# A change to a kernel

A Trainium2 kernel in raw Bass. Each change is traced through the code before it is run; then its result is given, and at the end why.

## The inputs

From the reference program:

~~~python
D_MODEL = 1024
BATCH = 1
SEQ = 256
DEPTH = 2
PLE_DIM = 256
N_HEADS = 16
HEAD_DIM = 64
ATT_DIM = N_HEADS * HEAD_DIM
NSA_KV_HEADS = 4
NSA_KV_DIM = NSA_KV_HEADS * HEAD_DIM
CMP_BLOCK = 32
CMP_STRIDE = 16
CMP_HIDDEN = 256
SEL_BLOCK = 64
SEL_TOPN = 16
WINDOW = 512
NSA_Q_BLOCK = 64
NSA_PROJ = ATT_DIM + 6 * NSA_KV_DIM + 3 * N_HEADS
MOBA_KV_HEADS = 4
MOBA_KV_DIM = MOBA_KV_HEADS * HEAD_DIM
MOBA_BLOCK = 256
MOBA_TOPK = 3
MOBA_Q_BLOCK = 16
N_GROUPS = 4
EXPERTS_PER_GROUP = 8
N_EXPERTS = N_GROUPS * EXPERTS_PER_GROUP
TOPK_IN_GROUP = 2
D_EXPERT = 128
NORM_EPS = 1e-6
FORCED_SCORE = 1e9
DEPTH_2 = 1
D_MIX = D_MODEL
D_POOL = D_MIX // 2
D_ATTN = D_MIX - D_POOL
POOL_WINDOWS = (2, 4, 8, 16)
N_POOL_GROUPS = len(POOL_WINDOWS)
POOL_GROUP_DIM = D_POOL // N_POOL_GROUPS
N_HEADS_2 = D_ATTN // HEAD_DIM
DILATION_PAIRS = ((128, 1), (512, 4), (2048, 16))
Q_BLOCK = 128
D_PROJ_IN = D_POOL + 3 * D_ATTN
D_FF = 2816
N_MOD = 9
EPS = 1e-6
_drawn_inputs = setup_inputs
def setup_inputs(seed=0):
    out = dict(first_inputs(seed))
    for name, value in second_inputs(seed + 1).items():
        if name != "x":
            out[name + "_2"] = value
    return out
def setup_inputs(seed=0):
    import zlib
    import numpy as np
    out = dict(_drawn_inputs(seed))
    spreads = {}
    factors = {'ln_ple': 2.721,
     'a_ck_pos': 4.009,
     'k_norm_shared': 3.111,
     'b_q_norm': 2.934,
     'moe_b_expert': 3.181,
     'b_ada_2': 4.014,
     'g_ffn1_2': 8.0,
     'g_mix_2': 6.733,
     'pool_scale_2': 8.0,
     'g_ffn2_2': 8.0}
    for name, (base, spread) in spreads.items():
        noise = np.random.default_rng([zlib.crc32(name.encode()), seed]).standard_normal(out[name].shape)
        drawn = base * np.exp(spread * noise) if base else spread * noise
        out[name] = jnp.asarray(drawn.astype(out[name].dtype))
    for name, factor in factors.items():
        out[name] = (out[name] * factor).astype(out[name].dtype)
    return out
~~~

## The kernel

This version passes the check below. Parts that the changes do not touch are left out, as marked.

~~~python
import collections
import math
from contextlib import ExitStack
import numpy as np
import concourse.bass as bass
from concourse import mybir
ALU = mybir.AluOpType
ACT = mybir.ActivationFunctionType
F32 = mybir.dt.float32
F32R = mybir.dt.float32r
AX = mybir.AxisListType.X
P = 128
D = 1024
TT = 2
# ... lines 15 to 25 left out
    at = 0
# ... lines 27 to 39 left out
    def up(self, name, *labels, by=1):
        self.count[name] += by
        for label in labels:
            self.value[label] = (self.handles[name], self.count[name])
        return self.handles[name]
    def restart(self):
        self.count, self.dry = {n: 0 for n in self.handles}, False
    def at(self, *label):
        if self.dry:
            return self.value.get(label, (self.handles["full"], 1))
        return self.value[label]
# ... lines 51 to 79 left out
def plan_stream(w):
# ... lines 81 to 137 left out
    chunks, loads, first = [], [], {}
# ... lines 139 to 150 left out
def program(nc, d, out, plan, first_chunk):
    with ExitStack() as ctx:
        def sb(name, shape, dt=F32):
            return ctx.enter_context(nc.sbuf_tensor(name, shape, dt))
        def ap(t, at, n, parts=P):
            return t[0:parts, at:at + n]
# ... lines 157 to 159 left out
        H = sb("H", [P, TT, D])
        XN = sb("XN", [P, TT, D])
# ... lines 162 to 165 left out
        TT_ = sb("TT", [P, 768], F32R)
        GI = sb("GI", [1, 2], mybir.dt.int32)
        AR = sb("AR", [P, 11008])
# ... lines 169 to 173 left out
        S = sb("S", [P, 640])
        iota = sb("iota", [P, 8])
        C = sb("C", [P, NCOL])
        epsc = sb("epsc", [P, 1])
# ... lines 178 to 193 left out
        names += ["x0", "x1", "gain", "cols", "kr", "ct", "pl", "br", "lm", "wp", "ag", "gf", "out00", "out01", "out10", "out11"]
        names += ["full", "whi", "wlo", "xraw", "act", "xsplit", "dve", "hnew", "hpool", "pool"]
        G = Signals({n: ctx.enter_context(nc.semaphore("s_" + n)) for n in names})
        up, at = G.up, G.at
# ... lines 198 to 202 left out
        def rs(t):
            return S[:, 6 + t:7 + t]
        def tok(t):
            return slice(128 * t, 128 * t + 128)
        def half(hf):
            return slice(512 * hf, 512 * hf + 512)
        def heads(v):
            return v.rearrange("p (h e) -> p h e", e=64)
        def two(v):
            return v.rearrange("p (a n) -> p a n", a=2)
        XNF = XN[:, :, :].rearrange("p a n -> p (a n)")
        PB = [ap(AR, 768 * i, 768) for i in range(3)]
        PT = [ap(AR, 2304 + 384 * i, 384) for i in range(4)]
        SQ = two(ap(AR, 2304, 1024))
        QN = two(ap(AR, 3840, 2048))
        KV = two(ap(AR, 5888, 3072))
        KS = [v.rearrange("p (g n) -> p g n", g=8) for v in (HT[:, :, :, :].rearrange("p a b n -> p (a b n)"), KL[:, :])]
        GT = two(S[:, 64:160])
        KB = TT_[:, 0:120].rearrange("p (g a n) -> p g a n", g=4, a=2)
        KK = [XNF[:, 1024 * i:1024 * i + 1024].rearrange("p (g n) -> p g n", g=4) for i in range(2)]
        BL = [ap(AR, 1024 * i, 1024).rearrange("p (t n) -> p t n", t=16) for i in range(2)]
        FL = ap(AR, 3328, 256)
        HR = ap(AR, 3328, 480).rearrange("p (a g n) -> p a g n", a=2, g=4)
        HTS = [two(S[:, 176 + 120 * i:296 + 120 * i]) for i in range(2)]
        CS = XNF[:, 0:480].rearrange("p (a h n) -> p a h n", a=2, h=16)
        PCT = QN[0:120, 1, 0:512]
        kc, s60 = VBK[0:60, 0, 0:64], S[0:60, 476:477]
        cm = two(S[:, 542:574])
        ss = two(S[:, 160:176])
        ss2 = two(S[:, 160:168])
        qss = two(S[:, 510:542])
        Z = two(ap(AR, 3840, 4096))
        AG = XNF[:, 0:1536].rearrange("p (g n) -> p g n", g=4)
        WP = AR[:, 10496:11008].rearrange("p (g n) -> p g n", g=4)
# ... lines 237 to 246 left out
        def p_of(m, t):
            return two(PB[m % 3][:, 0:512] if t else PB[m % 3][:, 512:768])
        def stat(m):
            s = 12 + 12 * (m % 4)
            return two(S[:, s:s + 4]), two(S[:, s + 4:s + 8]), two(S[:, s + 8:s + 12])
# ... lines 252 to 258 left out
        SG = [ap(AR, 256 * i, 256) for i in range(2)]
        HID = ap(AR, 512, 1024).rearrange("p (j a n) -> p j a n", j=2, a=2)
        ACC = [ap(AR, at_, 1024) for at_ in (9984, 9984, 1536, 2560, 1536, 2560, 1536, 9216, 2560)]
        XSH, XSL = (v[:, :].rearrange("p (t n) -> p t n", t=8) for v in (XHT, XLT))
        GAR = two(TT_[:, :])
# ... lines 264 to 267 left out
        YH, YL = KL[:, 0:1024], KL[:, 1024:2048]
        R = ap(AR, 6144, 1600)
        PL = ap(AR, 7744, 512)
        BR = AR[0:1, 6144:7168]
# ... lines 272 to 277 stand in the diff
        def rows_of(name, t, k):
            return H[:, t, k:D:8] if name == "mix0" else H[:, t, 128 * k:128 * k + 128]
        def by_group(t, hf):
            return H[:, t, half(hf)].rearrange("p (k n) -> p k n", k=4)
# ... lines 282 to 288 left out
        for name, n in (("L", 36), ("mg", 1), ("sg", 1), ("gx", 4), ("og", 4), ("g_eq", 4), ("g_t", 4), ("g_m", 1), ("sel", 32), ("x", 8),
# ... lines 290 to 292 left out
            v = two(R[:, at_:at_ + 2 * n])
# ... lines 294 to 301 left out
        for stage in ("ffn1", "ffn2"):
            for j in range(12):
                ada_due[stage, j] = [q // 4 for q in ada_quarters(stage, j - 1) if q % 4 == 3] if j else []
        POOLED = {"ffn1": (1,), "o2": (1,), "ffn2": ()}
        SHIFTED, WHOLE = ("ffn1", "mix2", "ffn2"), ("mix0", "nsa", "moba", "mixer")
        def h_labels(stage):
            return [("h", stage, t, hf) for t in range(TT) for hf in range(2)]
        def tensor_program(e):
# ... lines 310 to 328 left out
            def weights(halved=False):
                k = split_no[next_chunk()]
                e.wait_ge(*(at("wlo half", k) if halved else at("wlo", k)))
# ... lines 332 to 338 left out
                e.matmul(o, ah, bh, start=start, stop=False)
                e.matmul(o, ah, bl, start=False, stop=False)
                return e.matmul(o, al, bh, start=False, stop=stop)
# ... lines 342 to 350 stand in the diff
            def turn_half(name, t, a, stage, by):
                e.wait_ge(*at("h", stage, t, a))
                b = bank("fm", name, t, a, by=by, of=(2 * t, 2 * t + 1))
                for u in range(4):
                    ins = e.transpose(b[:, tok(u)], H[:, t, 512 * a + 128 * u:512 * a + 128 * u + 128], ID)
                ins.then_inc(up("full", ("fm", name, t, a)))
            def turn_rows(name, js, ready, of=tuple(range(8))):
                banks = [bank("fm", name, j, by=[("xs", name, 2 * j + 1)], of=of) for j in js]
                for t in range(TT):
                    e.wait_ge(*at(*ready[t]))
# ... lines 361 to 376 left out
            def narrow_rows(name, n, by, of=tuple(range(8))):
                b = bank("rows", name, by=by, of=of)
                e.wait_ge(*at("nr", name))
                for t in range(TT):
                    ins = e.matmul(b[:, n * t:n * t + n], NR[0:2 * n, tok(t)], col(f"sum{n}", 0, n)[0:2 * n, :], start=True, stop=True)
# ... lines 382 to 420 left out
            def first_products(x, pair, part, label, between=None):
                c = []
                for t in range(TT):
                    for i in range(2):
# ... lines 425 to 428 left out
                        for u in range(4):
                            e.wait_ge(*at("xs", x, t, 4 * i + u))
                            if t == 0 and u == 0:
                                e.wait_ge(*(at("wlo half", k) if i and k in halves else at("wlo", k)))
# ... lines 433 to 447 left out
            first = {}
# ... lines 449 to 532 left out
            def ada_sum(part, of=tuple(range(8))):
                e.wait_ge(*at("ada", part))
                if part % 3 == 2:
                    for hf in range(2):
                        b = bank("ada", part, hf, by=[("gate", part, hf)], of=of)
                        e.matmul(b[:, :], ones[:, :], ACC[part][:, half(hf)], start=True, stop=True).then_inc(up("full", ("adasum", part, hf)))
# ... lines 539 to 630 left out
            def experts(l, stage):
# ... lines 632 to 661 left out
                def ranks():
                    og = RV["og"]
                    b = bank("rank", l, by=[("rk", l)], of=(2,))
                    e.wait_ge(*at("first", l, "og"))
# ... lines 666 to 735 left out
                def down(s):
                    x = STEPS[s - 1][0]
                    first, last = s in (1, 8, 16), s in (7, 15, 19)
# ... lines 739 to 837 left out
            def nsa():
# ... lines 839 to 923 left out
                def ready(i):
# ... lines 925 to 932 left out
            def moba():
# ... lines 934 to 941 left out
                def ready(i):
# ... lines 943 to 948 left out
            def mixer(stage):
                def project_z(c):
                    project(("z", c), "mix2", lambda t: [("z", c, t)])
                def pool_mean(g, of):
                    b = bank("pm", g, by=[("pm", g)], of=of)
                    e.matmul(b[:, 0:256], Z[:, 0, tok(g)], AG[:, g, 0:256], start=True, stop=False)
                    e.matmul(b[:, 128:256], Z[:, 1, tok(g)], AG[:, g, 256:384], start=False, stop=True).then_inc(up("full", ("pm_full", g)))
# ... lines 956 to 964 left out
                project(("z", 3), "mix2", lambda t: [("z", 3, t)], between=lambda: turn_heads("zq", Z[:, :, 512:1024], range(8), [("z", 1, 1)]))
# ... lines 966 to 982 left out
                def ready(i):
                    turned = [("lo", "zq", 2 * i), ("lo", "zk", 2 * i)] if i % 2 == 0 else []
                    return turned + ([("tl",), ("z", 3, 1)] if i == 0 else [])
                attention("mixer", mix_pairs, keys, 4, ready, {0: pool_first, 1: pool_second, 2: pool_third}, stage="o2")
# ... lines 987 to 997 left out
            gated("ffn1", 11, ffn_view, "ffn1", "mix2")
            mixer("ffn1")
            out_project("o2", "mixer", (7,), "ffn2")
            gated("ffn2", 11, ffn_view, "ffn2")
# ... lines 1002 to 1019 left out
        def scalar_program(e):
            chunks = Ahead()
            def split(ns):
                for n in ns:
# ... lines 1024 to 1027 left out
                    e.activation(wh[:, k % WBUF, :], ring[:, n % RING, :], ACT.Copy, scale=1.0).then_inc(up("whi", ("whi", k)))
# ... lines 1029 to 1031 left out
            def split_half(n, x, b):
# ... lines 1033 to 1038 left out
                e.activation(h, r, ACT.Copy, scale=1.0).then_inc(up("whi", ("whi", k) if x else ("whi half", k)))
            def warm(name):
                e.activation(S[:, 9:10], epsc[:, 0:1], ACT.Sqrt, scale=1.0).then_inc(up("act", ("warm", name)))
            def squares(name, t, ready, halves_=(0, 1)):
                for hf in halves_:
# ... lines 1044 to 1052 stand in the diff
                    squares(name, t, lambda hf: ready(t, hf))
                roots(name)
            def roots(name):
                e.wait_ge(*at("ms", name))
                e.activation(S[:, 4:6], S[:, 4:6], ACT.Sqrt, scale=1.0 / D, bias=epsc[:, 0:1]).then_inc(up("act", ("rms", name)))
            def high_all(name, gain, groups):
                for i in groups:
                    if i % 2 == 0:
                        e.wait_ge(*at("fm", name, i // 2))
                    e.activation(XH[:, i, :], ps("fm", name, i // 2)[:, 256 * (i % 2):256 * (i % 2) + 256], ACT.Copy,
                                 scale=gain[:, i:i + 1]).then_inc(up("xraw", ("xh", name, i)))
            def router_high(name, n, c):
                e.wait_ge(*at("land", c))
                e.activation(router(n, 0), ring[:, c % RING, 0:8 * n].rearrange("p (t n) -> p t n", t=8), ACT.Copy, scale=1.0).then_inc(up("act", ("rwh", name)))
            def narrow_out(name, n):
                e.wait_ge(*at("narrow", name))
                e.activation(NR[0:2 * n, :], ps("narrow", name)[0:2 * n, 0:256], ACT.Copy, scale=1.0).then_inc(up("act", ("nr", name)))
            def turned(name, t, i):
                if i % 4 == 0:
                    e.wait_ge(*at("fm", name, t, i // 4))
                return ps("fm", name, t, i // 4)[:, tok(i % 4)]
            def high_rows(name, t, gain, groups=range(8)):
                for i in groups:
                    src = turned(name, t, i)
                    e.activation(XH[:, i, tok(t)], src, ACT.Copy, scale=gain[:, i:i + 1]).then_inc(up("xraw", ("xh", name, t, i)))
            def shifted_rows(name, t, gain, bias, groups):
                for i in groups:
                    src = turned(name, t, i)
# ... lines 1081 to 1094 stand in the diff
                shifted_rows(name, 0, gain, bias, range(4))
            def end(name, stage, gain, bias):
                n, b = *chunks.due(AHEAD), 1 if name == "mix2" else 2
# ... lines 1098 to 1105 stand in the diff
                for j, n in by_pairs(heads):
                    e.wait_ge(*at("th", name, j))
                    for u in range(2):
                        r = slice(64 * u, 64 * u + 64)
                        src = ps("th", name, j)[r, 0:256 * n].rearrange("p (a n) -> p a n", a=n)
                        for p in (0, 64) if both else (64 * u,):
                            ins = e.activation(dst(j + u, n)[p:p + 64], src, ACT.Copy, scale=gain if isinstance(gain, float) else gain[r, :])
                    ins.then_inc(up("act", ("hi", name, j)))
            def root(v, *ready):
                e.wait_ge(*at(*ready))
                return e.activation(v, v, ACT.Sqrt, scale=1.0 / 64, bias=epsc[0:v.shape[0], 0:1])
            def attention(name, pairs, jo, hooks={}, splits=()):
                n = len(pairs)
                for i in range(n + 3):
                    if i < n:
# ... lines 1121 to 1123 left out
                        for t in (1, 0):
                            o, w = p_of(i, t), 256 if t else 128
                            src = two(ps("s", name, i, t)[:, 0:2 * w])
                            e.wait_ge(*at("mn", name, i, t))
                            for u in range(2):
                                ins = e.activation(o[:, u, :], src[:, u, :], ACT.Exp, scale=1.0, bias=mn[:, t, u:u + 1], accum_out=sm[:, t, u:u + 1])
# ... lines 1130 to 1132 left out
                    if 2 <= i < n + 2:
                        m = i - 2
                        for u in range(2):
# ... lines 1136 to 1138 left out
                            e.activation(PT[2 * (m % 2) + u], ps("tu", name, m, u)[:, 0:384], ACT.Copy, scale=1.0).then_inc(up("act", ("pt", name, m, u)))
                    if i >= 3:
                        if (i - 2) % BRANCHES[name] == 0:
                            j = pairs[i - 3][0][0] // 2
                            e.wait_ge(*at("o", name, j))
                            e.activation(XH[:, jo + j, :], ps("o", name, j)[:, 0:256], ACT.Copy, scale=1.0).then_inc(up("xraw", ("xh", name, j)))
                    if i in splits:
                        take()
            def ada_sums(stage, j):
                for part in ada_due[stage, j]:
                    if part % 3 == 2:
                        for hf in range(2):
                            e.wait_ge(*at("adasum", part, hf))
                            e.activation(GTB[:, part // 3 % 2, half(hf)], ps("ada", part, hf)[:, :], ACT.Copy,
                                         scale=1.0 if part == 5 else 0.5).then_inc(up("act", ("gate", part, hf)))
            def gated(name, n, l):
# ... lines 1155 to 1160 left out
                def turn_hidden(j):
# ... lines 1162 to 1164 left out
                    e.activation(HT[:, j % 2, 0, :], ps("tn", name, j)[:, :], ACT.Copy, scale=1.0).then_inc(up("act", ("hth", name, j)))
# ... lines 1166 to 1179 left out
            def moe(l, stage):
                def high_part(t, hf):
                    e.wait_ge(*at("h", stage, t, hf))
                    e.activation(HH[:, t, 4 * hf:4 * hf + 4, :], by_group(t, hf), ACT.Copy, scale=1.0).then_inc(up("act", ("hh", l, t, hf)))
# ... lines 1184 to 1203 left out
            def experts(l):
                name = f"moe{l}"
                gain = col(f"ffn{l}", 0, 8)
                def turn_hidden(s):
# ... lines 1208 to 1211 left out
                    e.activation(HT[:, s % 2, 0, 0:n], ps("tn", name, s)[:, 0:n], ACT.Copy, scale=1.0).then_inc(up("act", ("hth", name, s)))
# ... lines 1213 to 1226 left out
                def y_high(x):
                    for hf in range(2):
# ... lines 1229 to 1231 left out
                        e.activation(YH[:, half(hf)], ps("yx", l, x, hf)[:, :], ACT.Copy, scale=1.0).then_inc(up("act", ("yh", l, x, hf)))
# ... lines 1233 to 1239 left out
                e.wait_ge(*at("rs", name))
                for t in range(TT):
                    e.wait_ge(*at("gu", name, 0, t))
                    e.activation(SG[t], ps("gu", name, 0, t)[:, 0:256], ACT.Silu, scale=rs(t)).then_inc(up("act", ("sg", name, 0, t)))
                for k in range(8):
                    e.wait_ge(*at("gax", l, k))
                    e.activation(XSH[:, k, :], ps("ga", l, k)[:, 0:384], ACT.Copy, scale=gain[:, k:k + 1]).then_inc(up("xraw", ("xh3", l, k)))
# ... lines 1247 to 1266 left out
            def ple(l, stage):
# ... lines 1268 to 1276 left out
                for hf in range(2):
# ... lines 1278 to 1282 left out
                    for t in range(TT):
# ... lines 1284 to 1290 left out
                        if hf == 0:
                            e.wait_ge(*at("rs", f"ple{l}"))
                        e.wait_ge(*at("pj", (f"ple{l}", hf), t))
                        e.activation(XN[:, t, half(hf)], ps("pj", (f"ple{l}", hf), t)[:, :], ACT.Sigmoid, scale=rs(t)).then_inc(up("act", ("sig", l, t, hf)))
            def nsa():
# ... lines 1296 to 1308 left out
                e.wait_ge(*at("rs", "mix0"))
                for t in range(TT):
                    e.wait_ge(*at("pj", "kv0", t))
                    e.activation(KV[:, t, half(0)], ps("pj", "kv0", t)[:, :], ACT.Copy, scale=rs(t)).then_inc(up("act", ("kv", 0, t)))
                e.wait_ge(*at("rows", "mix0"))
                gv = ps("rows", "mix0")[:, 0:96].rearrange("p (a n) -> p a n", a=2)
                for t in range(TT):
                    e.activation(GT[:, t, :], gv[:, t, :], ACT.Sigmoid, scale=rs(t)).then_inc(up("act", ("gt", t)))
                e.wait_ge(*at("cols"))
                e.activation(SC8, col("c", 0, 8), ACT.Silu, scale=1.0).then_inc(up("act", ("silu_c",)))
                def kv_part(c):
                    take(2)
                    for t in range(TT):
                        b = ps("pj", f"kv{c}", t)
                        e.wait_ge(*at("pj", f"kv{c}", t))
                        e.activation(KV[:, t, half(c)], b[:, :], ACT.Copy, scale=rs(t)).then_inc(up("act", ("kv", c, t)))
                        e.activation(SQ[:, t, 256 * c - 256:256 * c], b[:, 0:256], ACT.Square, scale=rs(t)).then_inc(up("act", ("kvsq", c, t)))
                def q_part(c):
                    for t in range(TT):
                        b = ps("pj", f"q{c}", t)
                        e.wait_ge(*at("pj", f"q{c}", t))
                        e.activation(QN[:, t, half(c)], b[:, :], ACT.Copy, scale=rs(t)).then_inc(up("act", ("q", c, t)))
                        if c:
                            e.wait_ge(*at("qss", 0, t))
                        e.activation(SQ[:, t, :], b[:, :], ACT.Square, scale=rs(t)).then_inc(up("act", ("qsq", c, t)))
# ... lines 1334 to 1345 left out
                root(S[:, 160:176], "kvss", 2, 1).then_inc(up("act", ("kvroot",)))
                def first_layer(i):
                    e.wait_ge(*at("fl halves", i))
                    e.activation(FL, ps("fl", i)[:, 0:256], ACT.Copy, scale=1.0).then_inc(up("act", ("fl copy", i)))
# ... lines 1350 to 1355 left out
                e.activation(HTS[0], two(ps("fl", 0)[:, 256:384])[:, :, 0:60], ACT.Gelu_apprx_tanh, scale=1.0).then_inc(up("act", ("gelu", 0)))
# ... lines 1357 to 1359 left out
                e.activation(kc, ps("kc")[0:60, 0:64], ACT.Copy, scale=1.0).then_inc(up("act", ("kcraw",)))
                e.activation(VBK[0:60, 0, 64:128], ps("kc")[0:60, 0:64], ACT.Square, scale=1.0, accum_out=s60).then_inc(up("act", ("kcsq",)))
                e.wait_ge(*at("kcsq"))
                e.activation(s60, s60, ACT.Sqrt, scale=1.0 / 64, bias=epsc[0:60, 0:1]).then_inc(up("act", ("kcroot",)))
# ... lines 1364 to 1384 left out
            def moba(stage):
# ... lines 1386 to 1399 left out
                e.wait_ge(*at("rs", "kv"))
                for t in range(TT):
                    e.wait_ge(*at("pj", "skv", t))
                    e.activation(KV[:, t, 0:512], ps("pj", "skv", t)[:, :], ACT.Copy, scale=rs(t)).then_inc(up("act", ("skv", t)))
                    e.activation(SQ[:, t, 0:256], ps("pj", "skv", t)[:, 0:256], ACT.Square, scale=rs(t)).then_inc(up("act", ("skvsq", t)))
                root(S[:, 160:168], "skvss", 1).then_inc(up("act", ("skvroot",)))
                for c in range(2):
                    if c == 0:
                        take(2)
                    for t in range(TT):
# ... lines 1410 to 1413 left out
                        e.activation(QN[:, t, half(c)], b[:, :], ACT.Copy, scale=rs(t)).then_inc(up("act", ("bq", c, t)))
                        e.wait_ge(*(at("bqss", 0, t) if c else at("skvss", t)))
                        e.activation(SQ[:, t, :], b[:, :], ACT.Square, scale=rs(t)).then_inc(up("act", ("bqsq", c, t)))
                    if c == 0:
# ... lines 1418 to 1420 left out
                        high(("bt", 0), range(8), every_other, S[:, 8:9])
                root(qss[:, :, 8:16], "bqss", 1, 1).then_inc(up("act", ("broot", 1)))
                def late_heads(*js):
                    high(("bt", 1), js, lambda j, n: every_other(8 + j, n), S[:, 8:9])
                attention("moba", moba_pairs, 0, {1: lambda: late_heads(0, 1, 2, 3), 2: lambda: late_heads(4, 5), 3: lambda: late_heads(6, 7)}, (4, 6))
            def mixer(stage):
                begin("mix2", stage, MT[:, 24:32], MT[:, 16:24], [("mod", 3), ("mod", 4)])
                end("mix2", stage, MT[:, 24:32], MT[:, 16:24])
                def z_part(c):
                    if c != 3:
                        take(2)
                    if c == 2:
                        e.wait_ge(*at("xs", "mix2", 1, 7))
                    for t in range(TT):
                        e.wait_ge(*at("pj", ("z", c), t))
                        e.activation(Z[:, t, half(c)], ps("pj", ("z", c), t)[:, :], ACT.Copy, scale=0.125 if c == 1 else 1.0).then_inc(up("act", ("z", c, t)))
                def pool_mean(g):
# ... lines 1438 to 1440 left out
                    e.activation(pooled(g), ps("pm", g)[:, 0:256], ACT.Copy, scale=1.0).then_inc(up("act", ("pm", g)))
                def pool_mix(g):
                    e.wait_ge(*at("px_full", g))
                    e.activation(pooled(g), ps("px", g)[:, 0:256], ACT.Copy, scale=col("pool", g)).then_inc(up("act", ("px", g)))
# ... lines 1445 to 1473 left out
            end("ffn1", "ple1", MT[:, 8:16], MT[:, 0:8])
            gated("ffn1", 11, "ffn1")
            mixer("ffn1")
            take(3)
            begin("ffn2", "o2", MT[:, 40:48], MT[:, 32:40], [("mod", 6), ("mod", 7)])
# ... lines 1479 to 1487 stand in the diff
                for n in ns:
                    k = split_no[n]
                    h = wh[:, k % WBUF, :]
# ... lines 1491 to 1507 left out
            def mean_of_all(name):
                for t in range(TT):
                    e.wait_ge(*at("sq", name, 1, t))
                e.tensor_tensor(S[:, 4:6], S[:, 0:2], S[:, 2:4], ALU.add).then_inc(up("dve", ("ms", name)))
            def inverse_root_of_all(name):
                e.wait_ge(*at("rms", name))
                e.reciprocal(S[:, 6:8], S[:, 4:6]).then_inc(up("dve", ("rs", name)))
# ... lines 1515 to 1529 stand in the diff
                    e.scalar_tensor_tensor(out=XL[:, i, :], in0=ps("fm", name, i // 2)[:, 256 * (i % 2):256 * (i % 2) + 256], scalar=gain[:, i:i + 1],
                                           in1=XH[:, i, :].bitcast(F32), op0=ALU.mult, op1=ALU.subtract).then_inc(up("xsplit", ("xs", name, i)))
            def router_low(name, n, c):
                e.wait_ge(*at("rwh", name))
                e.tensor_tensor(router(n, 1), ring[:, c % RING, 0:8 * n].rearrange("p (t n) -> p t n", t=8), router(n, 0).bitcast(F32), ALU.subtract).then_inc(up("dve", ("rwl", name), ("raw", c)))
            def rows(name, t, groups, free=()):
                for label in free:
                    e.wait_ge(*at(*label))
                for i in groups[::2]:
                    x, h, lo = (v[:, i:i + 2, tok(t)] for v in (XF, XH, XL))
# ... lines 1540 to 1543 left out
            def low_rows(name, t, gain, groups=range(8)):
                for i in groups:
                    if i % 4 == 0:
                        e.wait_ge(*at("xh", name, t, i + 3))
                    e.scalar_tensor_tensor(out=XL[:, i, tok(t)], in0=ps("fm", name, t, i // 4)[:, tok(i % 4)], scalar=gain[:, i:i + 1],
                                           in1=XH[:, i, tok(t)].bitcast(F32), op0=ALU.mult, op1=ALU.subtract).then_inc(up("xsplit", ("xs", name, t, i)))
            def split_half(n, x, b):
# ... lines 1551 to 1553 left out
                    halves.add(k)
                e.wait_ge(*at("whi", k) if x else at("whi half", k))
                e.tensor_tensor(lo, r, h.bitcast(F32), ALU.subtract).then_inc(up("wlo", ("wlo", k) if x else ("wlo half", k)))
            def shifted(name):
# ... lines 1558 to 1566 stand in the diff
                e.wait_ge(*at(*ready))
                if gate is None:
                    e.tensor_tensor(dst, b[:, :], dst, ALU.add).then_inc(up("hnew", ("h", stage, t, hf), ("hps", stage, t, hf)))
                    return
                for part in parts:
                    e.wait_ge(*at("gate", part, hf))
                e.tensor_tensor(tmp, b[:, :], gate[:, half(hf)], ALU.mult).then_inc(up("dve", ("hps", stage, t, hf)))
# ... lines 1574 to 1579 left out
                e.tensor_tensor(HL[:, t, c, :], by_group(t, hf), HH[:, t, c, :].bitcast(F32), ALU.subtract).then_inc(up("dve", ("hl", l, t, hf)))
            def out_project(stage, gate=None, parts=(), sums=(), following=None, gathered=None):
                for hf in range(2):
                    take()
# ... lines 1584 to 1590 stand in the diff
                            low_part(gathered, 0, 0)
                            low_part(gathered, 1, 0)
                            low_all(name, col(f"ffn{gathered}", 0, 8), range(4))
                            router_low(name, 36, routers[gathered])
                        if gathered is not None and hf and t:
                            take()
                        add_to_h(stage, t, hf, ps("pj", (stage, hf), t), ("pj", (stage, hf), t), gate, parts)
                    for part in sums if hf == 0 else ():
                        ada_turned(part)
            def sum_up(stage, n, gate, parts, following):
# ... lines 1601 to 1607 stand in the diff
            def low(name, heads, part, high_part, gain, both=False):
                for j, n in by_pairs(heads):
                    e.wait_ge(*at("hi", name, j))
# ... lines 1611 to 1621 left out
            def inverse(v, *ready):
                e.wait_ge(*at(*ready))
# ... lines 1624 to 1626 left out
            def q_norm(name, root, c):
# ... lines 1628 to 1630 left out
                for t in range(TT):
                    ins = spread(heads(QN[:, t, half(c)]), v[:, t, :], 8)
                ins.then_inc(up("dve", (name, c)))
            def attention(name, pairs, jo, gated=False, hooks={}, splits=(), behind_first=None):
# ... lines 1635 to 1653 left out
                for i in range(n + 3):
# ... lines 1655 to 1657 left out
                    if i < n:
                        mn = stat(i)[0]
                        for t in (1, 0):
                            w = 256 if t else 128
                            e.wait_ge(*at("s", name, i, t))
                            e.tensor_reduce(mn[:, t, :], two(ps("s", name, i, t)[:, 0:2 * w]), AX, ALU.max, negate=True).then_inc(up("dve", ("mn", name, i, t)))
# ... lines 1664 to 1712 left out
            def first_of(l, x, mx, n, names, ready):
                eq, t1, mn, oh = (RV[k] for k in names)
                e.wait_ge(*at(*ready))
# ... lines 1716 to 1722 left out
                e.tensor_tensor(oh, t1, mn.unsqueeze(2).broadcast_to([P, 2, n]), ALU.is_equal).then_inc(up("dve", ("first", l, names[3])))
            def tiles(l):
# ... lines 1725 to 1735 left out
                e.wait_ge(*at(*then(e.tensor_tensor(w, two(rk[:, 0:8]), off.unsqueeze(1).broadcast_to([P, 2, 4]), ALU.add), "place", l)))
# ... lines 1737 to 1751 left out
            def route(l):
# ... lines 1753 to 1761 left out
                e.wait_ge(*at("rs", f"moe{l}"))
# ... lines 1763 to 1772 left out
                e.wait_ge(*at("first", l, "og"))
# ... lines 1774 to 1782 left out
                e.wait_ge(*at("first", l, "o1"))
# ... lines 1784 to 1797 left out
                e.wait_ge(*at(*then(e.tensor_tensor(cb, cb, wide(S[:, 6:8], 8), ALU.mult), "cbs", l)))
# ... lines 1799 to 1843 left out
            def experts(l):
# ... lines 1845 to 1861 left out
                def y_low(x):
                    for hf in range(2):
                        e.wait_ge(*at("yh", l, x, hf))
                        e.tensor_tensor(YL[:, half(hf)], ps("yx", l, x, hf)[:, :], YH[:, half(hf)].bitcast(F32), ALU.subtract).then_inc(up("dve", ("yl", l, x, hf)))
                def own_rows():
# ... lines 1867 to 1869 left out
                    e.wait_ge(*at(*then(e.tensor_copy(hi, two(PL)), "plhi", l)))
                    e.tensor_tensor(lo, two(PL), hi.bitcast(F32), ALU.subtract).then_inc(up("dve", ("plsplit", l)))
# ... lines 1872 to 1909 left out
            def ple(l):
                name = f"ple{l}"
                gain, first_half, second_half = col(name, 0, 8), range(4), range(4, 8)
                def gate_rows(t, hf):
                    tmp, dst = XN[:, t, half(hf)], H[:, t, half(hf)]
# ... lines 1915 to 1925 left out
                rms(name)
# ... lines 1927 to 1929 left out
                gate_rows(1, 0)
                take()
                if l:
# ... lines 1933 to 1939 stand in the diff
                else:
                    take(1, 1)
                    gate_rows(0, 1)
# ... lines 1943 to 1948 left out
            def nsa():
# ... lines 1950 to 1957 left out
                rms("mix0")
# ... lines 1959 to 1979 left out
                e.tensor_copy(KR[:, 0:280], AR[:, 128:408]).then_inc(up("dve", ("fixed",)))
# ... lines 1981 to 1989 left out
                inverse(S[:, 160:176], "kvroot").then_inc(up("dve", ("kvinv",)))
# ... lines 1991 to 1994 left out
                e.tensor_scalar(S[:, 8:9], col("aq"), 0.125, None, ALU.mult).then_inc(up("dve", ("g8", "aq")))
# ... lines 1996 to 2006 left out
                low(("qt", 0), range(8), every_other, every_other, S[:, 8:9])
                def gelu():
                    x, u = two(ps("fl", 1)[:, 256:384])[:, :, 0:60], HTS[0]
# ... lines 2010 to 2015 left out
                    e.wait_ge(*at(*then(e.tensor_scalar(u, u, 0.5, 0.5, ALU.mult, ALU.add), "half")))
# ... lines 2017 to 2084 left out
            def moba():
# ... lines 2086 to 2089 left out
                rms("kv")
# ... lines 2091 to 2094 left out
                inverse(S[:, 160:168], "skvroot").then_inc(up("dve", ("skvinv",)))
# ... lines 2096 to 2098 left out
                e.tensor_scalar(S[:, 8:9], col("bq"), 0.125, None, ALU.mult).then_inc(up("dve", ("g8", "bq")))
                for c in range(2):
# ... lines 2101 to 2105 left out
                    if c == 0:
                        q_norm("bn", "broot", 0)
                        low("skt", range(4), lambda j, n: KS[1][:, j:4:2, :], lambda j, n: KS[0][:, j:4:2, :], col("ks"), True)
                        low(("bt", 0), range(8), every_other, every_other, S[:, 8:9])
                def late_heads(*js):
                    low(("bt", 1), js, lambda j, n: every_other(8 + j, n), lambda j, n: every_other(8 + j, n), S[:, 8:9])
# ... lines 2112 to 2114 left out
            def mixer():
                shifted("mix2")
# ... lines 2117 to 2139 left out
            e.tensor_copy(IDR[:, :], AR[:, 512:640]).then_inc(up("dve", ("ident",)))
            e.tensor_tensor(ID2[:, :], AR[:, 512:576], AR[:, 576:640], ALU.add).then_inc(up("dve", ("ident2",)))
            e.wait_ge(*at("tri"))
            e.tensor_copy(MK[:, :], AR[:, 0:128])
# ... lines 2144 to 2153 left out
            shifted("ffn1")
            gated("ffn1", 11, "ffn1")
            sum_up("ffn1", 11, GTB[:, 0, :], [2], "mix2")
            mixer()
            out_project("o2", GTB[:, 1, :], [5], (7,), "ffn2")
            shifted("ffn2")
# ... lines 2160 to 2172 stand in the diff
                e.wait_ge(*at("hps", stage, 1, hf))
                e.tensor_tensor(dst, dst, XN[:, 1, half(hf)], ALU.add).then_inc(up("hpool", ("h", stage, 1, hf)))
            def wait_h(stage):
# ... lines 2176 to 2185 left out
            e.memset(AR[:, 512:640], 0.0)
            e.memset(ones[:, :], 1.0)
            e.memset(epsc[:, :], EPS).then_inc(up("pool", ("zeros",)))
            e.wait_ge(*at("zeros"))
            e.affine_select(out=AR[:, 512:640], in_=AR[:, 512:640], compare_op=ALU.not_equal, fill=1.0, base=0, pattern=[[-1, P]],
# ... lines 2191 to 2194 left out
            e.memset(AR[:, 0:128], 0.0).then_inc(up("pool", ("zeros2",)))
            e.wait_ge(*at("zeros2"))
            e.affine_select(out=AR[:, 0:128], in_=AR[:, 0:128], compare_op=ALU.is_ge, fill=FAR, base=0, pattern=[[-1, P]],
                            channel_multiplier=1).then_inc(up("pool", ("tri",)))
            e.dma_start(AR[:, 128:408], d["kr"]).then_inc(up("kr", ("kr",), by=16), 16)
# ... lines 2200 to 2213 left out
            for hf in range(2):
                add_to_h("ffn1", hf)
            e.wait_ge(*at("fm", "mix2", 1, 1))
            e.dma_start(XNF[:, 0:1536], d["ag"]).then_inc(up("ag", ("ag",), by=16), 16)
            for hf in range(2):
                add_to_h("o2", hf)
            wait_h("o2")
# ... lines 2221 to 2226 stand in the diff
            group = {}
            for n, (_, width, chunk, of_group) in enumerate(plan):
                if n >= RING:
# ... lines 2230 to 2241 left out
                e.dma_start(ring[:, n % RING, 0:width], src).then_inc(up(f"w{n % NSEM}", ("land", n), by=16), 16)
                if n == 2:
                    e.dma_start(C[:, 8:NCOL], d["cols"][:, 8:NCOL]).then_inc(up("cols", ("cols",), by=16), 16)
# ... lines 2245 to 2251 stand in the diff
        programs = (tensor_program, scalar_program, vector_program, gpsimd_program, sync_program)
        for count in programs:
            count(Counting())
# ... lines 2255 to 2278 left out
    mult = (dist >= 0) * ((dist <= 128) * 1.0 + (dist % 4 == 0) + (dist % 16 == 0))
# ... lines 2280 to 2297 left out
    before = np.triu(np.ones((P, P), np.float32), 1)
# ... lines 2299 to 2301 left out
def pack(inp, cst):
# ... lines 2303 to 2306 left out
    def two(v):
        return np.tile(np.reshape(v, (64, 1)), (2, 1))
    def w2(v):
        return np.transpose(np.reshape(v, (2, P, 64)), (1, 0, 2)).reshape(P, 128)
    parts = {"mix0": f8(inp["ln_mix"][0]), "mix1": blocks(inp["ln_mix"][1]), "kv": blocks(inp["kv_norm"]),
             "ffn0": blocks(inp["ln_ffn"][0]), "ffn1": blocks(inp["ln_ffn"][1]), "ple0": blocks(inp["ln_ple"][0]), "ple1": blocks(inp["ln_ple"][1]),
             "g1": f8(inp["g_ffn1_2"]), "g2": f8(inp["g_mix_2"]), "g3": f8(inp["g_ffn2_2"]), "c": f8(inp["c_2"]),
             "aq": two(inp["a_q_norm"]), "ak0": two(inp["a_k_norm"][0, 0]), "ak1": two(inp["a_k_norm"][0, 1]),
             "ak2": two(inp["a_k_norm"][0, 2]), "ks": two(inp["k_norm_shared"]), "bq": two(inp["b_q_norm"]),
# ... lines 2316 to 2347 left out
~~~

## The check

Each version is built for the chip and then run in the instruction-level simulator with its race detector on. The run must end, and the outputs must be finite and agree with the reference within bounds. A version can fail by a data race, a semaphore race, a deadlock, NaN or inf, wrong values, a read of memory that it has not written, or a refusal by the build. The simulator fills memory that was never written with NaN and refuses most reads of bytes that still belong to an earlier tile.

## Change 1, to the kernel above

~~~diff
--- before.py
+++ after.py
@@ -272,6 +272,7 @@
         GTB = two(ap(AR, 7168, 2048))
         GF = ap(AR, 9216, 1024)
         SC8 = S[:, 576:584]
+        HG = two(ap(AR, 3840, 2048))
         MT = S[:, 584:632]
         def router(n, part):
             return TT_[:, 0:16 * n].rearrange("p (t a n) -> p t a n", t=8, a=2)[:, :, part, :]
@@ -342,9 +343,9 @@
             def x_of(k, t):
                 return XH[:, k, tok(t)], XL[:, k, tok(t)]
             def feature_major(name, t, by, of=tuple(range(8))):
-                e.wait_ge(*at("scaled", name, t))
                 for a in range(2):
                     b = bank("fm", name, t, a, by=by(a), of=of)
+                    e.wait_ge(*at("scaled", name, t, a))
                     for u in range(4):
                         ins = e.transpose(b[:, tok(u)], XN[:, t, 4 * a + u:D:8], ID)
                     ins.then_inc(up("full", ("fm", name, t, a)))
@@ -1044,9 +1045,15 @@
                     e.wait_ge(*at(*ready(hf)))
                     e.activation(XN[:, t, half(hf)], H[:, t, half(hf)], ACT.Square, scale=1.0,
                                  accum_out=S[:, t + 2 * hf:t + 2 * hf + 1]).then_inc(up("act", ("sq", name, t, hf)))
-            def root_of(name, t):
-                e.wait_ge(*at("ms", name, t))
-                e.activation(S[:, 4 + t:5 + t], S[:, 4 + t:5 + t], ACT.Sqrt, scale=1.0 / D, bias=epsc[:, 0:1]).then_inc(up("act", ("rms", name, t)))
+            def squares_and_root(name, t, ready, halves_):
+                if 0 in halves_:
+                    squares(name, t, ready, (0,))
+                e.wait_ge(*at("sq", name, t, 0))
+                e.activation(S[:, 10 + t:11 + t], S[:, t:t + 1], ACT.Identity, scale=1.0 / D, bias=epsc[:, 0:1]).then_inc(up("act", ("first", name, t)))
+                squares(name, t, ready, (1,))
+                e.wait_ge(*at("first", name, t))
+                e.wait_ge(*at("sq", name, t, 1))
+                e.activation(S[:, 4 + t:5 + t], S[:, t + 2:t + 3], ACT.Sqrt, scale=1.0 / D, bias=S[:, 10 + t:11 + t]).then_inc(up("act", ("rms", name, t)))
             def rms(name, ready):
                 warm(name)
                 for t in range(TT):
@@ -1081,14 +1088,15 @@
                     e.activation(XF[:, i, tok(t)], src, ACT.Identity, scale=gain[:, i:i + 1], bias=bias[:, i:i + 1]).then_inc(up("xraw", ("xf", name, t, i)))
             def scaled(name, t):
                 e.wait_ge(*at("rs", name, t))
-                e.activation(XN[:, t, :], H[:, t, :], ACT.Copy, scale=rs(t)).then_inc(up("act", ("scaled", name, t)))
+                for a in range(2):
+                    x, h = (v[:, t, :].rearrange("p (n e) -> p n e", e=8)[:, :, 4 * a:4 * a + 4] for v in (XN, H))
+                    e.activation(x, h, ACT.Copy, scale=rs(t)).then_inc(up("act", ("scaled", name, t, a)))
             def begin(name, stage, gain, bias, free):
                 warm(name)
                 if name == "ffn2":
                     for t in range(TT):
                         squares(name, t, lambda hf: ("h", stage, t, hf), (0,))
-                squares(name, 0, lambda hf: ("h", stage, 0, hf), (0, 1) if name == "mix2" else (1,))
-                root_of(name, 0)
+                squares_and_root(name, 0, lambda hf: ("h", stage, 0, hf), (0, 1) if name == "mix2" else (1,))
                 scaled(name, 0)
                 for label in free:
                     e.wait_ge(*at(*label))
@@ -1098,8 +1106,7 @@
                 split_half(n, 0, b)
                 shifted_rows(name, 0, gain, bias, range(4, 8))
                 split_half(n, 1, b)
-                squares(name, 1, lambda hf: ("h", stage, 1, hf), (0, 1) if name == "mix2" else (1,))
-                root_of(name, 1)
+                squares_and_root(name, 1, lambda hf: ("h", stage, 1, hf), (0, 1) if name == "mix2" else (1,))
                 scaled(name, 1)
                 shifted_rows(name, 1, gain, bias, range(8))
             def high(name, heads, dst, gain, both=False):
@@ -1479,9 +1486,15 @@
             end("ffn2", "o2", MT[:, 40:48], MT[:, 32:40])
             gated("ffn2", 11, "ffn2")
             warm("end")
-            for t in range(TT):
-                squares("end", t, lambda hf: ("h", "ffn2", t, hf))
-                root_of("end", t)
+            squares_and_root("end", 0, lambda hf: ("h", "ffn2", 0, hf), (0, 1))
+            e.wait_ge(*at("rs", "end", 0))
+            for hf in range(2):
+                e.wait_ge(*at("hg", 0, hf))
+                e.activation(HG[:, 0, half(hf)], HG[:, 0, half(hf)], ACT.Copy, scale=rs(0)).then_inc(up("act", ("final", 0, hf)))
+            squares_and_root("end", 1, lambda hf: ("h", "ffn2", 1, hf), (0, 1))
+            e.wait_ge(*at("rs", "end", 1))
+            e.wait_ge(*at("hg", 1, 1))
+            e.activation(HG[:, 1, half(1)], HG[:, 1, half(1)], ACT.Copy, scale=rs(1)).then_inc(up("act", ("final", 1, 1)))
         def vector_program(e):
             chunks, pieces = Ahead(), {"n": 0}
             def split(ns):
@@ -1515,15 +1528,9 @@
             def rms(name):
                 mean_of_all(name)
                 inverse_root_of_all(name)
-            def mean(name, t):
-                e.wait_ge(*at("sq", name, t, 1))
-                e.tensor_tensor(S[:, 4 + t:5 + t], S[:, t:t + 1], S[:, t + 2:t + 3], ALU.add).then_inc(up("dve", ("ms", name, t)))
             def inverse_root(name, t):
                 e.wait_ge(*at("rms", name, t))
                 e.reciprocal(rs(t), S[:, 4 + t:5 + t]).then_inc(up("dve", ("rs", name, t)))
-            def norm(name, t):
-                mean(name, t)
-                inverse_root(name, t)
             def low_all(name, gain, groups):
                 for i in groups:
                     e.wait_ge(*at("xh", name, i | 1))
@@ -1558,9 +1565,8 @@
                 n, b = chunks.one()[0], 1 if name == "mix2" else 2
                 split_half(n, 0, b)
                 rows(name, 0, range(4, 8))
-                mean(name, 1)
+                inverse_root(name, 1)
                 split_half(n, 1, b)
-                inverse_root(name, 1)
                 rows(name, 1, range(8))
             def add_to_h(stage, t, hf, b, ready, gate=None, parts=()):
                 dst, tmp = H[:, t, half(hf)], XN[:, t, half(hf)]
@@ -1584,7 +1590,7 @@
                     take(1, 1 if following and hf else AHEAD)
                     for t in range(TT):
                         if following and hf and t:
-                            norm(following, 0)
+                            inverse_root(following, 0)
                             rows(following, 0, range(4))
                         if gathered is not None and hf and t == 0:
                             name = f"moe{gathered}"
@@ -1601,7 +1607,7 @@
                 for t in range(TT):
                     for hf in range(2):
                         if t and hf == 0:
-                            norm(following, 0)
+                            inverse_root(following, 0)
                         elif t and following != "end":
                             rows(following, 0, range(4))
                         add_to_h(stage, t, hf, ps("y", stage, t, hf), ("y", stage, n - 1, t, hf), gate, parts)
@@ -1933,7 +1939,7 @@
                     ada_pieces(4)
                     take(1, 1)
                     gate_rows(0, 1)
-                    norm("ffn1", 0)
+                    inverse_root("ffn1", 0)
                     ada_turned(1)
                     rows("ffn1", 0, range(4))
                     gate_rows(1, 1)
@@ -2160,13 +2166,12 @@
             gated("ffn2", 11, "ffn2")
             sum_up("ffn2", 11, GTB[:, 0, :], [8], "end")
             e.wait_ge(*at("gf"))
-            for t in range(TT):
-                if t:
-                    norm("end", 1)
-                e.wait_ge(*at("rs", "end", t))
-                for hf in range(2):
-                    e.scalar_tensor_tensor(out=XN[:, t, half(hf)], in0=H[:, t, half(hf)], scalar=rs(t), in1=GF[:, half(hf)], op0=ALU.mult,
-                                           op1=ALU.mult).then_inc(up("dve", ("final", t, hf)))
+            e.wait_ge(*at("h", "ffn2", 1, 1))
+            e.tensor_tensor(HG[:, 1, half(1)], H[:, 1, half(1)], GF[:, half(1)], ALU.mult).then_inc(up("dve", ("hg", 1, 1)))
+            inverse_root("end", 1)
+            e.wait_ge(*at("rs", "end", 1))
+            e.wait_ge(*at("hg", 1, 0))
+            e.tensor_scalar(HG[:, 1, half(0)], HG[:, 1, half(0)], rs(1), None, ALU.mult).then_inc(up("dve", ("final", 1, 0)))
         def gpsimd_program(e):
             def add_to_h(stage, hf):
                 dst = H[:, 1, half(hf)]
@@ -2221,6 +2226,10 @@
             bias_row(8)
             e.dma_start(GF, d["g_final_2"].unsqueeze(0).broadcast_to([P, D])).then_inc(up("gf", ("gf",), by=16), 16)
             add_bias(8)
+            e.wait_ge(*at("gf"))
+            for t, hf in ((0, 0), (0, 1), (1, 0)):
+                e.wait_ge(*at("h", "ffn2", t, hf))
+                e.tensor_tensor(HG[:, t, half(hf)], H[:, t, half(hf)], GF[:, half(hf)], ALU.mult).then_inc(up("pool", ("hg", t, hf)))
         def sync_program(e):
             for t in range(TT):
                 e.dma_start(H[:, t, :], d["x"][0, tok(t), :]).then_inc(up(f"x{t}", ("x", t), by=16), 16)
@@ -2245,7 +2254,7 @@
             for t in range(TT):
                 for hf in range(2):
                     e.wait_ge(*at("final", t, hf))
-                    e.dma_start(out[0, tok(t), half(hf)], XN[:, t, half(hf)]).then_inc(up(f"out{t}{hf}", ("out", t, hf), by=16), 16)
+                    e.dma_start(out[0, tok(t), half(hf)], HG[:, t, half(hf)]).then_inc(up(f"out{t}{hf}", ("out", t, hf), by=16), 16)
             for t in range(TT):
                 for hf in range(2):
                     e.wait_ge(*at("out", t, hf))
~~~

### Trace

1. The diff, hunk by hunk.
   - New view `HG`, AR columns 3840 to 5888.
   - `feature_major` waits per half `("scaled", name, t, a)`, after `bank`.
   - `squares_and_root` replaces `root_of` and uses S columns 10 and 11.
   - `scaled` becomes two strided activations.
   - `begin` and `end` call the new helper.
   - The scalar tail scales HG in place.
   - The vector program loses `mean` and `norm`; `shifted`, `out_project`, `sum_up` and `ple` call only `inverse_root`.
   - The vector tail makes `hg 1 1` and `final 1 0`.
   - GpSimd makes three `hg` products.
   - Sync stores from HG.

2. Do the strided halves agree with the transposes? `XN[:, t, :]` viewed with e=8 is [128, 128, 8], and `[:, :, 4a:4a+4]` leaves [128, 128, 4]. For a=0 the columns are those with remainder 0 to 3 modulo 8; for a=1, 4 to 7. The transposes read `XN[:, t, 4 * a + u:D:8]`, u from 0 to 3, so remainder 4a+u: exactly the half just written. Input and output have equal shapes, and the scale is a per-partition pointer. The a=1 activation may run while TensorE transposes a=0. The runs are 16 bytes at a pitch of 32, with no shared byte. A race would be reported only if spans instead of bytes were compared, which nothing printed suggests.

3. Can moving the wait behind `bank` hang? Both waits precede the first transpose in either order, `bank` is called in the same sequence, and neither wait is signalled by TensorE itself at that point. The transposes of a=1 wait for both the bank and their scaled half. Nothing is lost.

4. Is the new root right? `Square` with `accum_out` at `t + 2 * hf` leaves half 0 in S[t] and half 1 in S[t+2]. After the wait on `("sq", name, t, 0)`, Identity gives S[10+t] = S[t]/D + eps. After waits on `first` and `sq 1`, the root is sqrt(S[t+2]/D + S[10+t]), the old value up to rounding. Same-engine reads of an accumulator and of a bias need semaphores; the Trainium skill's VectorE page reports such a ScalarE accumulator result read stale without one. All three waits are printed. For mix2 and end, half 0 is made inside. For ffn2, `begin` makes it for both t. For ffn1, half 0 comes from left-out lines, but the old `(1,)` call relied on the same S columns, through the only printed helper, which sets that label.

5. Are S[10] and S[11] free? Printed neighbours are S[9:10] for `warm`, S[8:9] for gains, and `stat` from 12 upwards. No printed line uses 10 or 11; left-out lines cannot be read. Reuse by the next norm is ordered: its ScalarE writer has passed the earlier `rs` wait in `scaled`, and `rs` follows `rms`.

6. S[4+t] has a new writer: formerly VectorE's add wrote it first. Could ScalarE overwrite it before an earlier reciprocal read it? The earlier reciprocal raises `rs`, which ScalarE awaited in the earlier `scaled`, or in ple1 through `("rs", "ple1")` before its sigmoid. That order holds. The rs column is rewritten after `rms`, which ScalarE raises after its own earlier reads of rs; those fed products consumed long before.

7. With `ms` gone, does any VectorE wait vanish that covered something else? `mean` waited on `sq` hf 1; `inverse_root` waits on `rms`, which comes after both sq labels on ScalarE. The new wait is stronger. In `shifted`, `inverse_root(name, 1)` moves ahead of `split_half(n, 1, b)`. ScalarE reaches `rms 1` after its own `split_half(n, 1, b)`. That call's printed signal is `whi`, which VectorE consumes; its left-out waits cannot be quoted. The old order already held VectorE before this split, at `sq` t=1 hf=1, which ScalarE also raises after its split. So no new cycle arises: from `sq 1` to `rms 1` ScalarE waits only on its own signals.

8. `sum_up` with following "end", trips by hand. t=0: h 0 0 and h 0 1 are added. t=1, hf=0: `inverse_root("end", 0)` awaits `rms end 0`, which needs only those two. Then h 1 0, then h 1 1. ffn2 is empty in `POOLED`, so VectorE makes all four. In `out_project` at hf=1, t=1, h of t=0 is complete and h 1 0 comes from GpSimd after its `hps`, so ScalarE's early squares of ffn2 also finish. For mix2 in `sum_up`, t=0 is complete before the wait.

9. The tail's waits. GpSimd waits for `gf`, then h 0 0, 0 1, 1 0, and writes HG for each, raising `pool`. ScalarE waits `rs end 0`, then hg 0 0 and hg 0 1, scaling in place. It then squares t=1, which needs h 1 0 and h 1 1; VectorE does not wait for ScalarE's final values. VectorE writes hg 1 1, awaits rms end 1, makes rs 1, waits on it and on hg 1 0, and scales. ScalarE waits `rs end 1` and hg 1 1. Sync gets final 0 0, 0 1, 1 1 from `act` and 1 0 from `dve`, every quarter once. Each label has one producer, each product has H, gain and inverse root once. No cycle is present.

10. Who else touches AR 3840 to 5888? Of the views whose definitions are printed, `QN` and `Z` cover it. Z is last read in the mixer by TensorE; the ffn2 products on TensorE come later in order, `h` of ffn2 hangs on them, and every HG writer waits for an `h`. During ffn2 the views whose definitions are printed are SG and HID below 1536, ACC[8] at 2560 to 3584, BR from 6144, GTB from 7168 and GF at 9216. HG lies clear of these. GF's load is awaited by GpSimd and by VectorE.

11. Legality: GpSimd's product has SBUF operands only, fp32; VectorE's `tensor_scalar` takes a [P,1] pointer; ScalarE's Copy in place reads and writes identical addresses. XN is still written by the squares, but sync no longer reads it. Nothing here offends a printed rule.

12. Weighing: no fault was met. The riskiest new access is the in-place scaling of HG by ScalarE after GpSimd's write, closed by `e.wait_ge(*at("hg", 0, hf))`. Remaining doubt lies in the interleaved XN halves and unseen users of S[10:12]. The forecast is a pass.

Verdict before the run: it passes the check (chance of passing: 83 in 100).

### Result

The version passed the check. It also gave the right result on a Trainium2 chip.

## Why change 1 passed

A near version failed with a data race:

~~~text
RaceCondition: Single-core race (core 0)
READ(H) without proper synchronization with prior op WRITE(H) which is DVE instruction #1280, but this READ is only synchronized with DVE instructions through #1279.
Prior Instruction I-5521 : DVE TensorTensor wait:S[s_dve]>=690 out=[dt.float32@H_set+1536:[[2048, 128], [1, 512]]] in=[dt.float32@H_set+1536:[[2048, 128], [1, 512]], dt.float32@XN_set+1536:[[2048, 128], [1, 512]]] op=AluOpType.add  update:S[s_hnew]++1
Current Instruction I-5527 : DVE TensorTensor out=[dt.float32@AR_set+4352:[[11008, 128], [1, 512]]] in=[dt.float32@H_set+1536:[[2048, 128], [1, 512]], dt.float32@AR_set+9728:[[11008, 128], [1, 512]]] op=AluOpType.mult  update:S[s_dve]++1
~~~

From that version to this one (the hunks that bear on the fault; 4 others are left out):

~~~diff
--- before.py
+++ after.py
@@ -2162,18 +2167,10 @@
             sum_up("ffn2", 11, GTB[:, 0, :], [8], "end")
             e.wait_ge(*at("gf"))
-            for t in range(TT):
-                if t:
-                    for hf in range(2):
-                        ins = e.tensor_tensor(HG[:, half(hf)], H[:, t, half(hf)], GF[:, half(hf)], ALU.mult)
-                    ins.then_inc(up("dve", ("hg",)))
-                    inverse_root("end", 1)
-                e.wait_ge(*at("rs", "end", t))
-                if t == 0:
-                    for hf in range(2):
-                        e.scalar_tensor_tensor(out=XN[:, t, half(hf)], in0=H[:, t, half(hf)], scalar=rs(t), in1=GF[:, half(hf)], op0=ALU.mult,
-                                               op1=ALU.mult).then_inc(up("dve", ("final", t, hf)))
-                else:
-                    e.wait_ge(*at("hg"))
-                    e.tensor_scalar(OUT[:, 0:512], HG[:, 0:512], rs(t), None, ALU.mult).then_inc(up("dve", ("final", t, 0)))
+            e.wait_ge(*at("h", "ffn2", 1, 1))
+            e.tensor_tensor(HG[:, 1, half(1)], H[:, 1, half(1)], GF[:, half(1)], ALU.mult).then_inc(up("dve", ("hg", 1, 1)))
+            inverse_root("end", 1)
+            e.wait_ge(*at("rs", "end", 1))
+            e.wait_ge(*at("hg", 1, 0))
+            e.tensor_scalar(HG[:, 1, half(0)], HG[:, 1, half(0)], rs(1), None, ALU.mult).then_inc(up("dve", ("final", 1, 0)))
         def gpsimd_program(e):
             def add_to_h(stage, hf):
~~~

The easiest place to break is VectorE's last product. `sum_up(..., "end")` ends with VectorE's add into half 1 of H for t=1, signalled on `hnew`. The tail then reads that half on the same engine: `e.tensor_tensor(HG[:, 1, half(1)], H[:, 1, half(1)], GF[:, half(1)], ALU.mult)`. The added `e.wait_ge(*at("h", "ffn2", 1, 1))` orders the read after the add's completion.

Between that add and its two products for t=1 the near version had only the waits on `gf` and, in the t=0 trip, on `("rs", "end", 0)`, and neither signal depends on the add. The second, I-5527, writes AR+4352 (3840 + 512) and reads H+1536 (1024 + 512), just written by I-5521. The message calls that read synchronized only through DVE #1279, while the add is #1280.

The rule comes from the message and from the VectorE skill page: program order and the DRAIN do not make a same-engine read-after-write safe. Before the change, `norm("end", 1)` came before the t=1 products, and its wait on `("sq", name, 1, 1)` covered the add, because ScalarE raises that label after its own wait on h.

The three GpSimd products each wait on their own `h`, and each in-place scaling waits on its `hg` and `rs`. Whether the near version goes wrong on a chip was not run.

The trace in hindsight. Step 9 settles most of the tail by listing the waits between engines, and step 10 adds "every HG writer waits for an `h`". Neither quotes the wait on `("h", "ffn2", 1, 1)` nor asks whether VectorE may read its own fresh add, which is where the near version raced; step 12 named ScalarE's in-place scaling as the riskiest access instead. Step 4 for ffn1, step 5 on S[10:12] and step 7 on the split's waits rested partly on left-out lines. The result settles these for the check, and the interleaved XN halves of step 2 as well.

To carry over. When a product is moved ahead of the statistic whose wait used to cover it, check that it waits on the completion of the last write to each operand, including a write by the same VectorE queue.
